# A change to a kernel

A Trainium2 kernel in Tile. Each change is traced through the code before it is run; then its result is given, and at the end why.

## The inputs

From the reference program:

~~~python
D_MODEL = 1024
BATCH = 1
SEQ = 1024
DEPTH = 2
DEC_BATCH = 8
DEC_SEQ = 16
PAST_LEN = 256
CHUNK = 64
HEAD_DIM = 64
N_A_LAYERS = DEPTH // 2
N_B_LAYERS = DEPTH - N_A_LAYERS
N_HEADS_A = 16
N_KV_A = 4
WINDOW = 128
A_BACK = WINDOW // CHUNK
N_HEADS_B = 16
B_BACK = 8
B_REACH = B_BACK * CHUNK
REL_CLIP = 128
N_BUCKETS = 32
T5_MAX_DIST = 128
D_FF = 2816
CONV_W = 3
LN_EPS = 1e-5
DEEPNORM_ALPHA = (2.0 * DEPTH) ** 0.25
DEEPNORM_BETA = (8.0 * DEPTH) ** -0.25
ATTN_SCALE = HEAD_DIM ** -0.5
NEG_INF = -1e30
kernel_name = 'yoco_streaming_swa_chunkband_encoder'
_drawn_inputs = setup_inputs
def setup_inputs(seed: int = 0) -> dict:
    key = jax.random.key(seed)
    ks = jax.random.split(key, 32)
    f32 = jnp.float32
    def nrm(k, shape, s):
        return jax.random.normal(k, shape, f32) * s
    a_rows = min(WINDOW, PAST_LEN)
    b_rows = min(B_REACH, PAST_LEN)
    beta = DEEPNORM_BETA
    return {
        'x_prompt': nrm(ks[0], (BATCH, SEQ, D_MODEL), 1.0),
        'x_sample': nrm(ks[1], (DEC_BATCH, DEC_SEQ, D_MODEL), 1.0),
        'c_prompt': nrm(ks[2], (BATCH, D_MODEL), 1.0),
        'c_sample': nrm(ks[3], (DEC_BATCH, D_MODEL), 1.0),
        'cache_a_k': nrm(ks[4], (N_A_LAYERS, DEC_BATCH, a_rows, N_KV_A, HEAD_DIM), 1.0),
        'cache_a_v': nrm(ks[5], (N_A_LAYERS, DEC_BATCH, a_rows, N_KV_A, HEAD_DIM), 1.0),
        'cache_b_k': nrm(ks[6], (DEC_BATCH, b_rows, N_HEADS_B, HEAD_DIM), 1.0),
        'cache_b_v': nrm(ks[7], (DEC_BATCH, b_rows, N_HEADS_B, HEAD_DIM), 1.0),
        'state_conv': nrm(ks[8], (DEPTH, DEC_BATCH, CONV_W - 1, 2 * D_FF), 1.0),
        'w_ada': nrm(ks[9], (DEPTH, D_MODEL, 6 * D_MODEL), 0.1 * D_MODEL ** -0.5),
        'b_ada': nrm(ks[10], (DEPTH, 6 * D_MODEL), 0.02),
        'ln_g': 1.0 + nrm(ks[11], (DEPTH, 2, D_MODEL), 0.02),
        'ln_b': nrm(ks[12], (DEPTH, 2, D_MODEL), 0.02),
        'w_qkv_a': nrm(ks[13], (N_A_LAYERS, D_MODEL, (N_HEADS_A + 2 * N_KV_A) * HEAD_DIM), D_MODEL ** -0.5),
        'w_o_a': nrm(ks[14], (N_A_LAYERS, N_HEADS_A * HEAD_DIM, D_MODEL), beta * (N_HEADS_A * HEAD_DIM) ** -0.5),
        'sinks_a': nrm(ks[15], (N_A_LAYERS, N_HEADS_A), 0.5),
        't5_table': nrm(ks[16], (N_BUCKETS, N_HEADS_A), 0.5),
        'w_ada_kv': nrm(ks[17], (D_MODEL, 2 * D_MODEL), 0.1 * D_MODEL ** -0.5),
        'b_ada_kv': nrm(ks[18], (2 * D_MODEL,), 0.02),
        'w_kv_b': nrm(ks[19], (D_MODEL, 2 * N_HEADS_B * HEAD_DIM), D_MODEL ** -0.5),
        'w_q_b': nrm(ks[20], (N_B_LAYERS, D_MODEL, N_HEADS_B * HEAD_DIM), D_MODEL ** -0.5),
        'w_o_b': nrm(ks[21], (N_B_LAYERS, N_HEADS_B * HEAD_DIM, D_MODEL), beta * (N_HEADS_B * HEAD_DIM) ** -0.5),
        'relpos_b': nrm(ks[22], (N_B_LAYERS, N_HEADS_B, 2 * REL_CLIP + 1), 0.5),
        'w_up': nrm(ks[23], (DEPTH, D_MODEL, 2 * D_FF), D_MODEL ** -0.5),
        'conv_w': nrm(ks[24], (DEPTH, CONV_W, 2 * D_FF), CONV_W ** -0.5),
        'conv_b': nrm(ks[25], (DEPTH, 2 * D_FF), 0.02),
        'w_down': nrm(ks[26], (DEPTH, D_FF, D_MODEL), beta * D_FF ** -0.5),
    }
def setup_inputs(seed=0):
    import zlib
    import numpy as np
    out = dict(_drawn_inputs(seed))
    spreads = {}
    factors = {'sinks_a': 61.937, 'relpos_b': 3.168, 'conv_b': 6.106, 't5_table': 2.885}
    for name, (base, spread) in spreads.items():
        noise = np.random.default_rng([zlib.crc32(name.encode()), seed]).standard_normal(out[name].shape)
        drawn = base * np.exp(spread * noise) if base else spread * noise
        out[name] = __import__('jax').numpy.asarray(drawn.astype(out[name].dtype))
    for name, factor in factors.items():
        out[name] = (out[name] * factor).astype(out[name].dtype)
    return out
~~~

## The kernel

This version passes the check below. Parts that the changes do not touch are left out, as marked.

~~~python
import math
from contextlib import ExitStack
import numpy as np
import concourse.bass as bass
import concourse.tile as tile
from concourse import mybir
from concourse.masks import make_identity
F32 = mybir.dt.float32
F32R = mybir.dt.float32r
AF = mybir.ActivationFunctionType
ALU = mybir.AluOpType
D = 1024
# ... lines 13 to 15 left out
NFF = 22
BLK = ((0, 384), (384, 384), (768, 384))
ALPHA = 4.0 ** 0.25
SCALE = 0.125
EPS = 1e-5
NP = (10, 6)
SB = ([0, 1, 2, 3], [0, 1, 2, 3])
TB = ([5, 6], [5, 6])
OB = ([7], [7])
LAG = (3, 2)
# ... lines 26 to 36 stand in the diff
for c in range(5):
    QAT[8 * c] = [(c + 1, None)]
    for j, k in enumerate((1, 3, 6)):
        QAT[8 * c + k] = [(c + 1, j)]
QAT.update({40: [(6, None)], 41: [(6, 0)], 43: [(6, 1)], 46: [(6, 2)], 48: [(7, None), (7, 0)], 49: [(7, 1)], 50: [(7, 2)]})
OAT = {51: (0, 1, 2), 52: (3,), 53: (4,), 54: (5,), 55: (6,)}
CAT = {52: 0, 53: 1, 54: 2, 55: 3, 56: 4, 57: 5, 58: 6}
WAT = {52: 0, 54: 1, 56: 3, 59: 2}
ITEMS = [24 + 3 * k for k in range(8)] + [51 + (3 * k) // 2 for k in range(8)]
EL = "p"
VA = (4, 5, 6, 7)
BIG = 1e30
class Ring:
    def __init__(self, items, first=()):
        self.items = items
        self.first = list(first)
        self.i = 0
    def next(self):
        if self.first:
            return self.first.pop(0)
        r = self.items[self.i % len(self.items)]
        self.i += 1
        return r
class Arena:
# ... lines 61 to 67 left out
    def ring(self, k, n):
        return Ring([self.take(n) for _ in range(k)])
# ... lines 70 to 82 left out
class Trunk:
    def __init__(self, ctx, tc, I, O):
        self.tc = tc
        self.nc = tc.nc
        self.I = I
        self.O = O
        nc = self.nc
# ... lines 90 to 106 stand in the diff
        ca = Arena(C)
        self.ident = ca.take(128)
        make_identity(nc, self.ident)
        self.adaT = ca.take(1008)
        self.lnT = ca.take(64)
        self.cT = ca.take(256)
        self.gbr = ca.ring(2, 144)
        self.sink = ca.take(18)
        self.sinkH = self.adaT[:, 992:1008]
        self.st = ca.ring(3, 12)
        self.sm = ca.ring(16, 2)
        self.PS = psp.tile([128, 8, 512], F32, name="PS")
        R = (256, 1024)
        self.kH = [dr.tile([2, R[l], 1024], F32, name=f"kH{l}") for l in range(2)]
        self.kS = [dr.tile([R[l], 128], F32, name=f"kS{l}") for l in range(2)]
        self.vH = [dr.tile([1024, R[l] // 64, 128], F32, name=f"vH{l}") for l in range(2)]
        self.vS = [dr.tile([128, R[l]], F32, name=f"vS{l}") for l in range(2)]
        self.oN = dr.tile([7, 128, 1024], F32, name="oN")
        self.oSD = dr.tile([4, 128, 128], F32, name="oSD")
        self.rD = [dr.tile([16, 1024], F32, name=f"rD{l}") for l in range(2)]
        self.xd = [dr.tile([TOK, D], F32, name=f"xd{i}") for i in range(3)]
# ... lines 128 to 133 stand in the diff
        self.ska = dr.tile([16, 128 * 384], F32, name="ska")
        self.skb = dr.tile([16, 128 * 768], F32, name="skb")
# ... lines 136 to 141 stand in the diff
        nc = self.nc
        if eng == "a":
            nc.scalar.copy(out, in_)
        elif eng == "v":
            nc.vector.tensor_copy(out, in_)
        else:
            nc.gpsimd.tensor_copy(out, in_)
    def eng(self, e):
        return self.nc.vector if e == "v" else self.nc.gpsimd
    def split(self, src, hi, lo, eh, el):
        self.copy(eh, hi, src)
        self.eng(el).tensor_sub(lo, src, hi.bitcast(F32))
    def wload(self, src, eh="a", el="p", dst=None):
        s = self.ws.next()
        self.nc.sync.dma_start(s, src)
        h, l = dst or self.wring.next()
        self.split(s, h, l, eh, el)
        self.step(self.bgrate)
        return h, l
# ... lines 161 to 172 left out
    def drain(self):
        while self.bg:
            for _ in self.bg.pop(0):
                pass
    def ada(self, gi, bank, ring=None):
        nc = self.nc
        ring = ring or self.ws
        ps = self.bank(bank)
        lead = [None] * 4
        for k in range(8):
            for hf in range(2):
                w = ring.next()
                nc.sync.dma_start(w, self.I["adaw"][gi, k, hf])
                for j in range(4):
                    with ExitStack() as es:
                        if lead[j] is not None:
                            es.enter_context(self.tc.issue_after(lead[j]))
                        if j:
                            es.enter_context(self.tc.high_priority())
                            es.enter_context(self.tc.issue_after(first))
                        mm = nc.tensor.matmul(
                            ps[32 * j : 32 * j + 32, hf * 256 : hf * 256 + 256],
                            self.cT[:, k * 32 : k * 32 + 32],
                            w[:, j * 256 : j * 256 + 256],
                            start=k == 0 and hf == 0,
                            stop=k == 7 and hf == 1,
                            tile_position=(0, 32 * j),
                            skip_group_check=True,
                        )
                    first = mm.ins if j == 0 else first
                    lead[j] = lead[j] or mm.ins
                yield
        row = ring.next()
        bsrc = self.I["adab"][gi : gi + 1, :]
        for j in range(4):
            nc.sync.dma_start(
                row[32 * j : 32 * j + 32, 512:1024].rearrange("p (h x) -> p h x", h=2),
# ... lines 210 to 212 left out
        gate = {1: (0, 0), 2: (1, 1), 5: (2, 0), 6: (3, 1)}.get(gi)
        if gate is not None:
            g, hf = gate
# ... lines 216 to 220 left out
        dst = self.adaT[:, gi * 144 : gi * 144 + 144].rearrange("p (h j i r) -> p h i j r", h=2, j=4, i=2)
        src = ps.rearrange("p (h i j r) -> p h i j r", h=2, i=2, j=4)
# ... lines 223 to 225 left out
    def affine(self, gi, v0, ln=None, e="p"):
        E = self.eng(e)
        t = self.gbr.next()
        G, B = t[:, 0:72], t[:, 72:144]
# ... lines 230 to 253 left out
    def mmT(self, w, out, s0, n):
        H = self.H
        i = 0
        for a, p in ((1, 0), (0, 1), (0, 0)):
            for k in range(8):
                mm = self.nc.tensor.matmul(
# ... lines 260 to 263 left out
    def mmX(self, out, t0, ws, kn, n):
        H = self.H
# ... lines 266 to 282 left out
    def kstore(self, l, c, bi, ps, tmp):
# ... lines 284 to 286 left out
        rows = slice(c * 128, c * 128 + 128)
        hl, t = tmp.next()
        m = min(n, 1024 - s0)
        hi, lo = hl[:, 0:m], hl[:, 384 : 384 + m]
# ... lines 291 to 302 left out
    def vproj(self, l, qs, banks, tmp, cut=NT):
        ws = [[self.wload(self.I[("wv0", "wv1")[l]][q, i]) for i in range(2)] for q in qs]
# ... lines 305 to 308 left out
    def vtile(self, l, q, t, w, banks, tmp):
        nc = self.nc
        o0 = (896, 512)[l]
        cs = slice(q * 256, q * 256 + 256)
        ps = self.bank(banks.next())
# ... lines 314 to 330 left out
    def attention(self, l, wk):
        nc, I = self.nc, self.I
# ... lines 333 to 347 left out
        x2 = Arena(self.X2)
# ... lines 349 to 375 left out
        E = self.ska if l == 0 else self.skb
# ... lines 377 to 397 left out
        self.wring = Ring(self.wslots[0:2])
# ... lines 399 to 556 left out
        def normalise(c, a, h):
            r = slice(64 * a, 64 * a + 64)
            q = slice(h * 512, h * 512 + 512)
            src = self.rD[l][2 * c + a : 2 * c + a + 1, q]
            st = nc.sync.dma_start(rb[r, :], bass.AP(src.tensor, src.offset, [[0, 64], [1, 512]]))
            self.lastdma = st.ins
            last = (c, a, h) == (7, 1, 1)
# ... lines 564 to 574 left out
        def ocast(c):
            hi, lo = oview(c)
# ... lines 577 to 607 left out
        def item_scores(x):
# ... lines 609 to 621 left out
            sm = self.sm.next()
# ... lines 623 to 653 left out
        def item_out(x):
# ... lines 655 to 672 left out
            elif l or s == 7:
                src = so if l else self.so
# ... lines 675 to 683 left out
        for c in range(8):
            for a in range(2):
                head = Head()
                head.c, head.a = c, a
                for h in range(2):
                    half = Half(c, a, h)
                    halves.append(half)
                    work += [Pair(head, g, half) for g in (2 * h, 2 * h + 1)]
        def finish(k):
            x = halves[k]
            values(x)
            if x.h:
# ... lines 696 to 698 left out
                elif l == 0 and c == 3:
# ... lines 700 to 708 left out
        items = [item(p, s) for p in range(2) for s in range(8)]
        self.wo = {}
        steps = []
        for i, x in enumerate(work):
# ... lines 713 to 716 left out
            for c, bi in QAT.get(i, ()) if l == 0 or i > 1 else ():
                if bi is None:
# ... lines 719 to 726 left out
            if not self.bg and len(sbk.items) == 4:
                sbk.items = [0, 1, 2, 3, 4]
            for _ in range(ITEMS.count(i)):
                steps += items.pop(0)
            for _ in range(min(len(steps), 1 + (len(steps) > 4) + (len(steps) > 8))):
# ... lines 732 to 738 left out
        assert not items
        for f in steps:
            f()
        sums(halves[-1])
        weigh(halves[-1])
        for k in range((len(work) - 2 - lag) // 2 + 1, len(halves)):
            finish(k)
    def kv(self, hmring):
# ... lines 747 to 753 stand in the diff
                return body[p][:, 0:1728].rearrange("p (k n) -> p k n", k=3)[:, ks, NB[n][2] : NB[n][3]]
            x = self.wslots[1][p][:, 512 : 512 + m] if n else body[p][:, 1728 : 1728 + m]
            return x.unsqueeze(1)
        T1S = F[:, 6180:8484].rearrange("p (k t i) -> p k t i", k=4, i=64)
        TT = self.tviews() + [T1]
        p1s = [F[:, 8484:8804], F[:, 8804:9060]]
        hl = [F[:, o : o + 1024].bitcast(F32R) for o in (9060, 10084)]
        hv, vv = Ring(hl), Ring([F[:, o : o + 512] for o in (11108, 11620)])
        X2 = self.X2
        last = self.wslots[2:4] + [(X2[:, o : o + 1024], X2[:, o + 1024 : o + 2048]) for o in (0, 2048)]
        def vload(ch, slots):
            return [self.wload(I["wv1"][ch, j], el="v", dst=d) for j, d in enumerate(slots)]
        def vtile(ch, t, w, bank):
            ps = self.bank(bank)
            self.mmX(ps, t * 128, w, 2, 512)
            ts = slice(t * 128, t * 128 + 128)
            if t < 8:
# ... lines 771 to 773 left out
                nc.scalar.copy(h4[:, :, 0, :], p3)
# ... lines 775 to 777 left out
                )
            if t >= 4:
                v = vv.next()
                cs = slice(ch * 512, ch * 512 + 512)
                nc.scalar.copy(v, ps)
                nc.sync.dma_start(O["vb"][t * 128 - 512 : t * 128 - 384, cs], v)
# ... lines 784 to 791 stand in the diff
        self.tsums(raws, order, T1S, TT)
        def kout(c, u):
            rows = slice(c * 128, c * 128 + 128)
            hi, lo = hl
            nc.scalar.copy(hi, u[:, 2:1026])
            nc.vector.tensor_sub(lo, u[:, 2:1026], hi.bitcast(F32))
            for x, t in enumerate((hi, lo)):
                nc.sync.dma_start(self.kH[1][x, rows, :], t.bitcast(F32))
            nc.sync.dma_start(O["kb"][rows, :], u[:, 514:1154])
            nc.sync.dma_start(self.kS[1][rows, :], u[:, 1026:1154])
        sub = Ring(self.subslots(self.wslots[0:2]).items[0:3])
        narrow = self.ws
        wide = Ring(narrow.items + [F[:, o : o + 1024] for o in (3876, 4900)])
        for m in range(4):
# ... lines 806 to 812 left out
            self.products(sa, sg, ua, ug, S, p1s, sub, TT, after, {0: "first", 3: "last"}.get(m))
            kout(2 * m, ua)
        self.ws = Ring(narrow.items + [F[:, o : o + 1024] for o in (6180, 11108)])
        w = vload(1, last)
        self.ws = narrow
        banks = Ring([6, 7, 0, 1, 2, 3, 4, 5])
        for t in range(NT):
            vtile(1, t, w, banks.next())
        self.load_hm(hmring, self.affine(4, (8, 9), 1))
    def load_hm(self, ring, aff):
        nc = self.nc
        G, B = aff
        for t in range(NT):
            s = ring.next()
            nc.sync.dma_start(s, self.hmD[t])
            s3 = s.rearrange("p (c t) -> p c t", t=128)
            if t < 8:
                for c in range(8):
                    nc.scalar.activation(s3[:, c, :], s3[:, c, :], AF.Identity, bias=B[:, c, 0:1], scale=G[:, c, 0:1])
            else:
                self.sample_affine(s3, s3, G, B, 0, 8, "v")
            sl = slice(t * 128, t * 128 + 128)
            self.split(s3, self.H[:, 0, :, sl], self.H[:, 1, :, sl], "a", "v")
    def ln_region(self):
        fa = Arena(self.F)
# ... lines 838 to 840 left out
        self.yg = y.ring(2, 384)
        self.at = y.ring(2, 384)
        for k in ("hf", "xr", "tmp"):
            setattr(self, k, fa.take(1024))
        self.E = fa.take(704)
        self.cw = fa.take(176)
        self.uo = [fa.take(198) for _ in range(2)]
        for k in ("gateS", "gateP", "lng", "lnb"):
            setattr(self, k, fa.take(1024))
        y = fa.take(1152)
        self.ya = Ring([y[:, i * 384 : i * 384 + 384] for i in range(3)])
        self.zt = fa.take(1024)
        assert fa.o <= self.NF, fa.o
    def ln_consts(self, l, i):
        self.ln_gates(l, i)
        self.ln_rows(l, i)
    def ln_gates(self, l, i):
        nc = self.nc
        g = self.gd[2 * l + i]
        nc.sync.dma_start(self.gateP, bass.AP(g.tensor, g.offset, [[0, 128], [1, D]]))
        nc.sync.dma_start(self.gateS, bass.AP(g.tensor, g.offset + D, [[D, 8], [0, 16], [1, D]]))
    def ln_rows(self, l, i):
        nc = self.nc
        ln = (2 * l + i) * 2
        for t, k in ((self.lng, ln), (self.lnb, ln + 1)):
            s = self.I["ln"][k : k + 1, :]
            nc.sync.dma_start(t, bass.AP(s.tensor, s.offset, [[0, 128], [1, D]]))
# ... lines 868 to 886 left out
    def norm_last(self, t, x, s, ydst, junk):
        nc = self.nc
        nc.vector.tensor_scalar_mul(s, s, -1.0 / D)
        rr, mm = self.sm.next(), self.sm.next()
        v, r, m = rr[:, 0:1], rr[:, 1:2], mm[:, 0:1]
        nc.scalar.activation(junk, x, AF.Square, bias=s, accum_out=v)
        nc.vector.tensor_scalar(v, v, 1.0 / D, EPS, op0=ALU.mult, op1=ALU.add)
        self.rsqrt(r, v)
        if t in VT:
            nc.vector.scalar_tensor_tensor(x, x, s, self.lng, op0=ALU.add, op1=ALU.mult)
            nc.vector.scalar_tensor_tensor(x, x, r, self.lnb, op0=ALU.mult, op1=ALU.add)
        else:
            nc.vector.tensor_mul(m, s, r)
            nc.scalar.activation(x, x, AF.Identity, bias=m, scale=r)
            nc.gpsimd.tensor_mul(x, x, self.lng)
            nc.vector.tensor_add(x, x, self.lnb)
        nc.sync.dma_start(ydst[t * 128 : t * 128 + 128, :], x)
    def norm_tail(self, t, x, xdst, aff, save, tb, eh, er, xrr, hfr, el="v", va=(), hdst=None):
        nc = self.nc
        mean, r = self.stats(x)
        nc.vector.tensor_scalar(x, x, mean, r, op0=ALU.subtract, op1=ALU.mult)
        sl = slice(t * 128, t * 128 + 128)
        if aff is not None:
            G, B = aff
            if save:
                zt = self.zt
            h3 = hfr.next().rearrange("p (c t) -> p c t", t=128)
            for hf in range(2):
                ps = self.bank(tb.next())
                for c in range(4):
                    nc.tensor.transpose(
                        ps[:, c * 128 : c * 128 + 128], x[:, (hf * 4 + c) * 128 : (hf * 4 + c) * 128 + 128], self.ident
                    )
                if t < 8:
                    for c in range(4):
                        cc = hf * 4 + c
                        src = ps[:, c * 128 : c * 128 + 128]
                        if cc in va:
                            nc.vector.tensor_scalar(
                                h3[:, cc, :], src, G[:, cc, 0:1], B[:, cc, 0:1], op0=ALU.mult, op1=ALU.add
                            )
                        else:
                            nc.scalar.activation(h3[:, cc, :], src, AF.Identity, bias=B[:, cc, 0:1], scale=G[:, cc, 0:1])
                else:
                    self.sample_affine(h3[:, hf * 4 : hf * 4 + 4, :], ps.rearrange("p (c t) -> p c t", t=128), G, B, hf * 4, 4, "v")
                if save:
                    nc.scalar.copy(zt[:, hf * 512 : hf * 512 + 512], ps)
            self.split(h3, self.H[:, 0, :, sl], self.H[:, 1, :, sl], eh, el)
            if hdst is not None:
                nc.sync.dma_start(hdst[t].rearrange("p (c t) -> p c t", t=128), h3)
            if save:
                nc.sync.dma_start(self.hmD[t], zt)
        xr = xrr.next() if xrr else x
        self.eng(er[0]).tensor_mul(xr, x, self.lng)
        self.eng(er[1]).tensor_add(xr, xr, self.lnb)
        nc.sync.dma_start(xdst[sl, :], xr)
    def sample_affine(self, dst, src, G, B, c0, nc_, e):
        E = self.eng(e)
# ... lines 945 to 951 left out
    def residual(self, t, xsrc, ring=None):
        x = (ring or self.xring).next()
        self.nc.sync.dma_start(x, xsrc[t * 128 : t * 128 + 128, :])
        return x
    def woload(self, l, i):
        X1, X2 = self.X1, self.X2
# ... lines 958 to 962 left out
    def out_proj(self, l, xsrc, xdst, aff):
        nc, I, H = self.nc, self.I, self.H
        w = [self.wo[i] if i in self.wo else self.woload(l, i) for i in range(8)]
        w0, w1 = w[0:4], w[4:8]
        self.wring = Ring(self.wslots[3:4] + self.wslots[0:3])
# ... lines 968 to 971 left out
        tb = Ring([4, 5, 6, 7])
        hfr = Ring([self.hf, self.zt])
        order = (8, 0, 1, 2, 3, 4, 5, 6, 7)
# ... lines 975 to 980 left out
        for t in order:
# ... lines 982 to 985 left out
            gate = self.gateP if t < 8 else self.gateS
            for hf in range(2):
                cs = slice(hf * 512, hf * 512 + 512)
# ... lines 989 to 991 left out
    def tsums(self, ring, order, T1S, TT):
        nc = self.nc
        E = nc.vector if len(TT) == 4 else nc.gpsimd
        for t in order:
# ... lines 996 to 998 left out
            b11, b12, b21, b22 = s4[:, 0:4, 0], s4[:, 0:4, 1], s4[:, 4:8, 0], s4[:, 4:8, 1]
# ... lines 1000 to 1007 left out
            if len(TT) == 4:
                n = t // 5
                c = slice(64 * t - 320 * n, 64 * t - 320 * n + 64)
                for ks in (slice(0, 3), slice(3, 4)):
                    hi, lo = (TT[3](p, ks, n)[:, :, c] for p in range(2))
# ... lines 1013 to 1016 left out
    def tviews(self):
        X1, X2 = self.X1, self.X2
        TT = [(X1[:, 0:2304], X1[:, 2304:4608]), (X1[:, 4608:6912], X1[:, 6912:9216]), (X2[:, 0:2304], X2[:, 2304:4608])]
        return [[x.rearrange("p (k n) -> p k n", k=4) for x in t] for t in TT]
    def products(self, sa, sg, ua, ug, S, p1s, sub, TT, after, when=None):
# ... lines 1022 to 1035 left out
        a11, a12, a21, a22 = sa[:, 0:512], sa[:, 512:1024], sg[:, 0:512], sg[:, 512:1024]
        E = nc.gpsimd
# ... lines 1038 to 1041 left out
        def read(d, a, ps, n):
# ... lines 1043 to 1045 left out
            if a is None:
                nc.scalar.copy(d, v(ps))
            else:
                nc.vector.tensor_add(d, v(ps), a if len(a.shape) == 3 else v(a))
        def evict(q, ps, n):
            p1 = p1s[n]
            a0, a1, g0, g1 = (halves(u, h, n) for u in (ua, ug) for h in range(2))
            early = when == "first"
            if q == 11:
                nc.scalar.copy(p1, ps[:, 0 : NB[n][3] - NB[n][2]])
            elif q == 21:
                read(a0, None, ps, n)
            elif q == 22:
                d = a1 if not early else p1
                read(a1, d, ps, n)
            elif q == 2:
                d = a1 if early else p1
                read(a1, d, ps, n)
            elif q == 3:
                read(g1, p1, ps, n)
            elif q == 4:
                read(g0, p1, ps, n)
            else:
                read(g1, g1, ps, n)
                if early:
                    read(a1, a1, ps, n)
        src = {11: a11, 2: S2, 21: a12, 3: S3, 1: S1, 4: a22, 22: a21}
        group = {11: 0, 21: 0, 2: 1, 3: 1, 4: 1, 1: 2, 22: 2}
        order = {None: (11, 2, 21, 3, 1, 4, 22), "first": (11, 21, 22, 2, 3, 1, 4), "last": (11, 2, 3, 1, 4, 21, 22)}[when]
        for i, q in enumerate(order):
            w = sub.next()
            self.split(src[q], *w, "a", "v")
            x = operand(q)
            start = q in (11, 2, 1) or (q == 22 and when == "first")
            for n in range(2):
                m = NB[n][3] - NB[n][2]
                ps = self.bank(2 * group[q] + n)
                c = 0
                for a, p in ((1, 0), (0, 1), (0, 0)):
                    for k in range(4):
                        self.pairmm = nc.tensor.matmul(
# ... lines 1087 to 1091 left out
                            skip_group_check=True,
                        ).ins
                        c += 1
                evict(q, ps, n)
            after(i, q)
    def subslots(self, ws):
        return Ring([tuple(w[i][:, h * 512 : h * 512 + 512] for i in range(2)) for w in ws for h in range(2)])
    def ffn(self, l, xsrc, xdst, affs):
        nc, I, O, H, F = self.nc, self.I, self.O, self.H, self.F
        nc.sync.dma_start(self.cw, I["cw"][l])
        cw = self.cw.rearrange("p (c w) -> p c w", w=4)
        E4 = self.E.rearrange("p (c s q) -> p c s q", c=44, s=8)
        st = F[:, 10492 : 10492 + 704]
        nc.sync.dma_start(st, I["sc"][l])
        s4 = st.rearrange("p (c s q) -> p c s q", c=44, s=8)
        t1 = F[:, 11196 : 11196 + 352].rearrange("p (c s) -> p c s", s=8)
        def wb(i):
            return cw[:, :, i : i + 1].to_broadcast([128, 44, 8])
        g = nc.gpsimd
        g.tensor_mul(E4[:, :, :, 0], s4[:, :, :, 0], wb(0))
# ... lines 1112 to 1118 stand in the diff
        T1S = F[:, 2706 : 2706 + 2304].rearrange("p (k t i) -> p k t i", k=4, i=64)
        TT = self.tviews()
        wide = Ring(self.ws.items + [F[:, 11644:12668], F[:, 8700:9724]])
        narrow = self.ws
        ub = Ring([0, 1, 2, 3, 6, 7])
        UB = ((0, 384), (380, 388), (764, 388))
        def tapper(cc):
            def tap(o, u, i):
                nc.vector.scalar_tensor_tensor(o, u, cw[:, cc, i : i + 1], o, op0=ALU.mult, op1=ALU.add)
# ... lines 1128 to 1134 left out
        def rows(j, gg, src):
            uo = self.uo[gg].rearrange("p (j s r) -> p j s r", s=9, r=2)
            nc.scalar.copy(uo[:, j % 11], src.rearrange("p (s q) -> p s q", q=16)[:, :, 0:2])
            if j % 11 == 10:
                nc.sync.dma_start(O["conv"][l, gg, j // 11], self.uo[gg])
        def conv_block(ps, j, gg, bi, y):
# ... lines 1141 to 1143 left out
            nc.scalar.activation(
                y, ps[:, off : off + 384], AF.Identity, bias=cw[:, cc, 3:4], scale=cw[:, cc, 2:3]
# ... lines 1146 to 1149 left out
            elif bi == 1:
                tap(y, ps[:, 3:387], 1)
                tap(y, ps[:, 2:386], 0)
            else:
# ... lines 1154 to 1156 left out
                rows(j, gg, ps[:, 258:402])
        def conv_row(u, j, gg, y):
            cc = j + 22 * gg
            tap = tapper(cc)
            nc.scalar.activation(y, u[:, 2:1154], AF.Identity, bias=cw[:, cc, 3:4], scale=cw[:, cc, 2:3])
            tap(y[:, 0:1024], u[:, 1:1025], 1)
            tap(y[:, 0:1024], u[:, 0:1024], 0)
            samples(y[:, 1024:1152], u[:, 1026:1154], cc, tap)
            rows(j, gg, u[:, 1024:1168])
# ... lines 1166 to 1174 stand in the diff
                    ps = self.bank(ub.next())
# ... lines 1176 to 1182 stand in the diff
            nc.sync.dma_start(sg, I["wup"][l, j + 22])
            ua, ug = us.next(), us.next()
            y = []
# ... lines 1186 to 1200 stand in the diff
        self.tsums(Ring([F[:, 1536:2560], F[:, 8700:9724], F[:, 11644:12668]]), (0, 1, 2, 3, 4, 8, 5, 6, 7), T1S, TT)
        for u in us.items:
            nc.gpsimd.memset(u[:, 0:2], 0.0)
        for j in range(NPL, NFF):
            spair(j)
            if l == 0 and j == 2:
                self.tables_b(self.ws.next())
            if l == 0 and 3 <= j < 19:
                with self.tc.issue_after(self.pairmm):
# ... lines 1210 to 1312 stand in the diff
        f = self.F[:, 8192:9216]
        nc.sync.dma_start(f[0:32, 0:384], I["onehot"])
        nc.sync.dma_start(f[0:32, 384:400], I["t5"])
        ps = self.bank(6)
        nc.tensor.matmul(ps[0:16, 0:384], f[0:32, 384:400], f[0:32, 0:384], start=True, stop=True)
        nc.vector.tensor_scalar_mul(f[0:16, 400:784], ps[0:16, 0:384], -1.0)
        nc.sync.dma_start(self.ea, f[0:16, 400:784])
    def tables_b(self, t):
        nc, I = self.nc, self.I
# ... lines 1322 to 1326 left out
    def skew_b(self, h):
        src = self.eb[h : h + 1, :]
        self.nc.sync.dma_start(
            self.skb[h : h + 1, :].rearrange("h (q w) -> h q w", w=768),
            bass.AP(src.tensor, src.offset, [[768, 1], [0, 128], [1, 768]]),
        )
    def skew(self, l):
        e, sk, w = ((self.ea, self.ska, 384), (self.eb, self.skb, 768))[l]
        src = e[0:1, :]
        self.nc.sync.dma_start(
            sk.rearrange("h (q w) -> h q w", w=w), bass.AP(src.tensor, src.offset, [[w, 16], [0, 128], [1, w]])
        )
    def load(self, dst, src):
        self.tc.keep_in_program_order(self.nc.sync.dma_start(dst, src))
    def ada_half(self, h, bank, ring, row, t):
        nc = self.nc
        ps = self.bank(bank)
        for k in range(8):
            w = ring.next()
# ... lines 1346 to 1356 left out
        with self.tc.high_priority():
            nc.vector.tensor_add(row[:, 0:256], ps[:, 0:256], row[:, 256:512])
            for i in range(2):
                nc.tensor.transpose(ps[:, i * 128 : i * 128 + 128], row[:, i * 128 : i * 128 + 128], self.ident)
            dst = self.adaT[:, 0:144].rearrange("p (w h c i r) -> p h i w c r", w=2, h=2, c=2, i=2)
            src = ps[:, 0:256].rearrange("p (i w c r) -> p i w c r", i=2, w=2, c=2)
            for i in range(2):
                nc.vector.tensor_copy(dst[:, h, i], src[:, i, :, :, 0:9])
            c = slice(36 * h, 36 * h + 36)
            nc.vector.tensor_scalar_add(t[:, c], self.adaT[:, 72 + 36 * h : 72 + 36 * h + 36], 1.0)
            nc.vector.tensor_copy(t[:, 72 + 36 * h : 72 + 36 * h + 36], self.adaT[:, c])
    def first_h(self, t, x3, bi, h):
        nc = self.nc
        G, B = (t[:, o : o + 72].rearrange("p (c r) -> p c r", r=9) for o in (0, 72))
# ... lines 1371 to 1373 left out
        if n > m:
            xm = x3[:, c0 : c0 + 4, m:n]
            self.sample_affine(xm, xm, G, B, c0, 4, "p")
        for c in range(c0, c0 + 4):
            nc.scalar.activation(x3[:, c, 0:m], x3[:, c, 0:m], AF.Identity, bias=B[:, c, 0:1], scale=G[:, c, 0:1])
            self.split(x3[:, c, :], self.H[:, 0, c, s0 : s0 + n], self.H[:, 1, c, s0 : s0 + n], "v", "v")
    def opening(self):
        nc, I = self.nc, self.I
        ct = self.F[:, 12288:12544]
        nc.sync.dma_start(ct, I["cT"])
        row = [self.F[:, 10240 + 512 * h : 10752 + 512 * h] for h in range(2)]
        ring = Ring([self.F[:, i * 1024 : i * 1024 + 1024] for i in range(10)])
# ... lines 1386 to 1389 left out
        nc.scalar.activation(c3, s3, AF.Exp, scale=-1.0)
# ... lines 1391 to 1434 left out
    def build(self):
        nc, I, O = self.nc, self.I, self.O
# ... lines 1437 to 1442 left out
        aff = self.affine(0, (3, 4), 0)
# ... lines 1444 to 1469 left out
def layout(x):
# ... lines 1471 to 1473 left out
    rows = np.concatenate([g["x_prompt"][0], g["x_sample"].reshape(128, D)], 0)
# ... lines 1475 to 1545 left out
def kernel(**inputs):
# ... lines 1547 to 1551 left out
    I = {
# ... lines 1553 to 1555 left out
    O = {k: nc.dram_tensor(f"out_{k}_dram", s, F32, kind="ExternalOutput").ap() for k, s in OUTS.items()}
# ... lines 1557 to 1560 left out
~~~

## The check

Each version is built for the chip and then run in the instruction-level simulator with its race detector on. The run must end, and the outputs must be finite and agree with the reference within bounds. A version can fail by a data race, a semaphore race, a deadlock, NaN or inf, wrong values, a read of memory that it has not written, or a refusal by the build. The simulator fills memory that was never written with NaN and refuses most reads of bytes that still belong to an earlier tile. Tile gives a tile its slot at its first write; tiles of one tag take their slots in the order in which the code first writes them, while other ready work may be reordered; a deadlock over slots is found when the kernel is built.

## Change 1, to the kernel above

~~~diff
--- before.py
+++ after.py
@@ -26,11 +26,10 @@
 VT = (0, 3, 6, 7)
 NB = ((0, 5, 0, 320), (5, 9, 320, 576))
 LV = ((0, 1, 2, 8, 3, 4, 5, 6, 7), (0, 1, 2, 6, 7, 8, 3, 4, 5))
-GR = ((0, 1, 2), (6, 7, 8), (3, 4, 5))
-GB = ((6, 7, 0, 1, 2, 3), (4, 5, 6, 7, 0, 1), (2, 3, 4, 5, 6, 7))
-TBG = ((2, 3), (0, 1), (0, 1))
+NK = NFF // 2
 NPL = 2
 KEEP = (4, 6)
+TAILS = ({2: 8, 6: 0, 10: 1}, {2: 2, 4: 3})
 BGA = 0.6
 BGF = 1.3
 QAT = {}
@@ -90,17 +89,20 @@
         mem = ctx.enter_context(tc.tile_pool(name="mem", bufs=1))
         psp = ctx.enter_context(tc.tile_pool(name="psp", bufs=1, space=bass.MemoryType.PSUM))
         dr = ctx.enter_context(tc.tile_pool(name="dr", bufs=1, space=bass.MemoryType.DRAM))
+        self.x2p = ctx.enter_context(tc.tile_pool(name="x2p", bufs=1))
+        self.w0p = ctx.enter_context(tc.tile_pool(name="w0p", bufs=1))
         self.x1p = ctx.enter_context(tc.tile_pool(name="x1p", bufs=1))
         self.H = mem.tile([128, 2, 8, TOK], F32R, name="H")
-        NW = 4
+        NW = 3
         wh = mem.tile([128, NW, 1024], F32R, name="wh")
         wl = mem.tile([128, NW, 1024], F32R, name="wl")
         ws = mem.tile([128, 2, 1024], F32, name="ws")
-        self.wslots = [(wh[:, i], wl[:, i]) for i in range(NW)]
+        self.wslots = [None] + [(wh[:, i], wl[:, i]) for i in range(NW)]
         self.w2 = (wh, wl)
+        self.take_w0(F32R)
         self.wring = Ring(self.wslots)
         self.ws = Ring([ws[:, i] for i in range(2)])
-        self.X2 = mem.tile([128, 4608], F32R, name="X2")
+        self.X2 = self.x2p.tile([128, 4608], F32R, name="x2r", tag="x2")
         self.NF = 12672
         self.F = mem.tile([128, self.NF], F32, name="F")
         C = mem.tile([128, 1830], F32, name="C")
@@ -128,6 +130,8 @@
         self.hmD = dr.tile([NT, 128, 1024], F32, name="hmD")
         self.hD = dr.tile([NT, 128, 1024], F32, name="hD")
         self.actD = dr.tile([NFF, 128, TOK], F32, name="actD")
+        self.actS = dr.tile([NK, 2, 128, 1024], F32, name="actS")
+        self.wT = [dr.tile([NK, 2, 128, 1024], F32, name=f"wT{l}") for l in range(2)]
         self.gd = dr.tile([4, 9, D], F32, name="gd")
         self.ea = dr.tile([16, 384], F32, name="ea")
         self.eb = dr.tile([16, 768], F32, name="eb")
@@ -136,6 +140,11 @@
         self.bg = []
         self.bgacc = 0
         self.items = []
+    def take_w0(self, dt):
+        t = self.w0p.tile([128, 2048], dt, name="w0r" if dt == F32R else "w0f", tag="w0")
+        self.w0 = (t[:, 0:1024], t[:, 1024:2048])
+        if dt == F32R:
+            self.wslots[0] = self.w0
     def bank(self, i):
         return self.PS[:, i]
     def copy(self, eng, out, in_):
@@ -747,7 +756,7 @@
         nc, I, O, H, F = self.nc, self.I, self.O, self.H, self.F
         S = [F[:, o : o + 512] for o in (0, 512, 1024)]
         us = Ring([F[:, o : o + 1170] for o in (1536, 2706)])
-        body = [self.w2[a][:, 2:4].rearrange("p s c -> p (s c)") for a in range(2)]
+        body = [self.w2[a][:, 1:3].rearrange("p s c -> p (s c)") for a in range(2)]
         def T1(p, ks, n):
             m = NB[n][3] - NB[n][2]
             if ks.start < 3:
@@ -784,8 +793,8 @@
                 if t == 8:
                     nc.sync.dma_start(self.vS[1][:, cs], v)
         w = vload(0, self.wslots)
-        banks = Ring([2, 3, 4, 5, 6, 7])
-        order = (0, 1, 2, 6, 7, 8, 3, 4, 5)
+        banks = Ring([5, 6, 7, 0, 1, 2])
+        order = (0, 1, 2, 3, 8, 4, 5, 6, 7)
         raws = Ring([F[:, o : o + 1024] for o in (1536, 2560, 3876, 4900)])
         for t in order:
             vtile(0, t, w, banks.next())
@@ -1112,7 +1121,8 @@
         g.tensor_mul(t1, s4[:, :, :, 1], wb(1))
         g.tensor_add(E4[:, :, :, 0], E4[:, :, :, 0], t1)
         g.tensor_mul(E4[:, :, :, 1], s4[:, :, :, 1], wb(0))
-        ys = Ring([F[:, o : o + 1152] for o in (10492, 6396, 7548)])
+        yact = F[:, 10492:11644]
+        ygate = [F[:, o : o + 1152] for o in (6396, 7548)]
         us = Ring([F[:, o : o + 1170] for o in (1536, 2706, 3876)])
         S1, S2, S3 = [F[:, o : o + 512] for o in (0, 512, 1024)]
         p1s = [F[:, 9724:10044], F[:, 10044:10300]]
@@ -1166,9 +1176,35 @@
         def gated(j, ya, yg):
             nc.scalar.activation(yg, yg, AF.Gelu_apprx_tanh)
             nc.gpsimd.tensor_mul(yg, yg, ya)
-            nc.sync.dma_start(self.actD[j], yg)
+            if j % 2:
+                nc.sync.dma_start(self.actD[j], yg)
+                self.pend.append(j // 2)
+            else:
+                for r in (slice(0, 512), slice(1024, 1152)):
+                    nc.sync.dma_start(self.actD[j][:, r], yg[:, r])
+        def act_sums():
+            for m in self.pend:
+                a11, a21 = ygate[0][:, 0:512], ygate[0][:, 512:1024]
+                a12, a22 = ygate[1][:, 0:512], ygate[1][:, 512:1024]
+                nc.gpsimd.tensor_add(a22, a21, a22)
+                nc.gpsimd.tensor_sub(a21, a11, a21)
+                nc.gpsimd.tensor_sub(a11, a22, a11)
+                nc.gpsimd.tensor_sub(a12, a12, a11)
+                for i in range(2):
+                    nc.sync.dma_start(self.actS[m, i], ygate[i][:, 0:1024])
+            self.pend = []
+        def weight_sums(m):
+            b11, b12, b21, b22 = (t[:, o : o + 512] for t in self.w0 for o in (0, 512))
+            for i in range(2):
+                nc.sync.dma_start(self.w0[i], I["wdn"][l, 2 * m + i])
+            nc.gpsimd.tensor_sub(b11, b12, b11)
+            nc.gpsimd.tensor_sub(b12, b22, b12)
+            nc.gpsimd.tensor_sub(b22, b22, b11)
+            nc.gpsimd.tensor_sub(b21, b22, b21)
+            for i in range(2):
+                nc.sync.dma_start(self.wT[l][m, i], self.w0[i])
         def plain(j):
-            y = [ys.next(), ys.next()]
+            y = [yact, ygate[j % 2]]
             for gg in range(2):
                 w = self.wload(I["wup"][l, j + 22 * gg])
                 for bi, (s0, n) in enumerate(UB):
@@ -1176,7 +1212,7 @@
                     self.mmT(w, ps, s0, n)
                     conv_block(ps, j, gg, bi, y[gg][:, bi * 384 : bi * 384 + 384])
             gated(j, *y)
-        sub = self.subslots(self.wslots)
+        sub = self.subslots(self.wslots[1:4])
         def spair(j):
             sa, sg = self.ws.next(), self.ws.next()
             nc.sync.dma_start(sa, I["wup"][l, j])
@@ -1186,15 +1222,22 @@
             def after(i, q):
                 if i % 2 == 0:
                     self.step(1)
+                if i == 1:
+                    act_sums()
+                if i == 2 and j in wsum:
+                    weight_sums(wsum.index(j))
                 if q == 4:
-                    y.append(ys.next())
+                    y.append(ygate[j % 2])
                     conv_row(ug, j, 1, y[0])
             self.products(sa, sg, ua, ug, (S1, S2, S3), p1s, sub, TT, after, "first" if j == NPL else None)
-            ya = ys.next()
+            ya = yact
             conv_row(ua, j, 0, ya)
             gated(j, ya, y[0])
+        self.pend = []
+        wsum = [2, 3] + list(range(4, NFF - 1, 2))
         for j in range(NPL):
             plain(j)
+        self.take_w0(F32)
         self.ws = wide
         if l == 0:
             self.bg = [self.ada(g, 7, wide) for g in (3, 4, 5, 6)]
@@ -1210,103 +1253,174 @@
                     self.skew_b(j - 3)
         self.drain()
         self.ws = narrow
-        self.down(l, xsrc, xdst, affs)
-    def down(self, l, xsrc, xdst, affs):
-        nc, I, F = self.nc, self.I, self.F
-        z = Ring([F[:, o : o + 1024] for o in (1152, 2176, 3200)])
-        self.hf = F[:, 4224:5248]
-        self.zt = F[:, 5248:6272]
+        self.down(l, xsrc, xdst, affs, act_sums)
+    def down(self, l, xsrc, xdst, affs, act_sums):
+        nc, I, F, H = self.nc, self.I, self.F, self.H
+        ws = self.wslots
+        def quad(x):
+            return [x[:, i * 512 : i * 512 + 512] for i in range(4)]
+        X2 = self.x2p.tile([128, 4608], F32, name="x2f", tag="x2")
+        q5, u4 = quad(F[:, 0:2048]), quad(F[:, 2048:4096])
+        c11, p1 = quad(X2[:, 0:2048]), quad(X2[:, 2048:4096])
+        cs = [self.w0[0][:, o : o + 512] for o in (0, 512)]
+        self.hf = F[:, 5120:6144]
         self.gateS, self.gateP = F[:, 6272:7296], F[:, 7296:8320]
-        xr = Ring([F[:, o : o + 1024] for o in ((8320, 9344) if l else (8320,))])
-        spare = F[:, 9344:10368]
+        xr, self.zt = Ring([F[:, 8320:9344]]), F[:, 9344:10368]
         self.lng, self.lnb = F[:, 10368:11392], F[:, 11392:12416]
         narrow = self.ws
-        slots = narrow.items + [F[:, 0:1024]]
-        self.ws = Ring(slots + [self.hf if l else spare], slots + [F[:, 11644:12668], F[:, 8700:9724]])
-        acts = Ring([(self.X1[:, i * 768 : i * 768 + 384], self.X1[:, i * 768 + 384 : i * 768 + 768]) for i in range(6)])
-        ws = self.wslots
-        order = [ws[2], ws[3], ws[0], ws[1]] + [tuple(self.X1[:, o + 1024 * a : o + 1024 * a + 1024] for a in range(2)) for o in (4608, 6656)]
-        if l == 0:
-            order += [(self.X2[:, o : o + 1024], self.X2[:, o + 1024 : o + 2048]) for o in (0, 2048)]
-        else:
-            order += [tuple(self.H[:, a, 0:8, :].rearrange("p c t -> p (c t)")[:, i * 1024 : i * 1024 + 1024] for a in range(2)) for i in range(6)]
-        self.wring = Ring(order)
-        hfr, hfe, zts = Ring([self.hf]), Ring([self.hf, F[:, 0:1024]]), Ring([self.zt, spare])
-        aff = None
-        def fetch(j, t0):
-            w = self.wload(I["wdn"][l, j])
-            hi, lo = acts.next()
+        z = Ring([F[:, 4096:5120]] + narrow.items[0 : 1 + l])
+        raws = [w[:, i * 512 : i * 512 + 512] for w in [self.w0[1]] + narrow.items for i in range(2)]
+        early = Ring(raws + [F[:, o : o + 512] for o in (0, 512, 1024)])
+        late = Ring(raws)
+        subs = self.subslots(ws[1:4])
+        X1 = self.X1
+        acts = Ring([(X1[:, o : o + 640], X1[:, o + 640 : o + 1280]) for o in range(0, 8960, 1280)])
+        hfr = Ring([self.hf])
+        wdn, wT, actD, actS = I["wdn"][l], self.wT[l], self.actD, self.actS
+        lo_half, hi_half = slice(0, 512), slice(512, 1024)
+        def weight(src, ring=None):
+            hi, lo = subs.next()
+            raw = ring.next() if ring else lo.bitcast(F32)
+            nc.sync.dma_start(raw, src)
+            self.split(raw, hi, lo, "a", "v")
+            return hi, lo
+        def act(src, sample=None):
+            n = 512 if sample is None else 640
+            hi, lo = (t[:, 0:n] for t in acts.next())
             raw = lo.bitcast(F32)
-            nc.sync.dma_start(raw, self.actD[j][:, t0 * 128 : t0 * 128 + 384])
-            self.copy("a", hi, raw)
-            nc.vector.tensor_sub(lo, raw, hi.bitcast(F32))
-            return w, (hi, lo)
-        def mm(j, w, a, gi, i):
-            for hf in range(2):
-                ps = self.bank(GB[gi][2 * i + hf])
-                for c, (p, q) in enumerate(((1, 0), (0, 1), (0, 0))):
-                    self.downmm = nc.tensor.matmul(
-                        ps,
-                        a[p][:, i * 128 : i * 128 + 128],
-                        w[q][:, hf * 512 : hf * 512 + 512],
-                        start=j == 0 and c == 0,
-                        stop=j == NFF - 1 and c == 2,
-                    ).ins
-        def evict(t, gi, i):
+            nc.sync.dma_start(raw[:, 0:512], src)
+            if sample is not None:
+                nc.sync.dma_start(raw[:, 512:640], sample)
+            self.split(raw, hi, lo, "a", "v")
+            return hi, lo
+        def mm(ps, a, i, w, first, last):
+            for c, (p, q) in enumerate(((1, 0), (0, 1), (0, 0))):
+                self.downmm = nc.tensor.matmul(
+                    ps,
+                    a[p][:, i * 128 : i * 128 + 128],
+                    w[q],
+                    start=first and c == 0,
+                    stop=last and c == 2,
+                    skip_group_check=True,
+                ).ins
+        def prompt(j, n):
+            return actD[j][:, n]
+        def sample(j):
+            return actD[j][:, 1024:1152]
+        def fetch(q, m):
+            e, o = 2 * m, 2 * m + 1
+            w2 = None
+            if q == 1:
+                a, w = act(prompt(e, lo_half), sample(e)), weight(wdn[e][:, lo_half], early)
+            elif q == 2:
+                a, w = act(prompt(o, lo_half), sample(o)), weight(wdn[o][:, lo_half], early)
+            elif q == 5:
+                a, w = act(actS[m, 1][:, hi_half]), weight(wT[m, 0][:, lo_half])
+            elif q == 6:
+                a, w = act(actS[m, 0][:, lo_half], sample(e)), weight(wT[m, 1][:, hi_half])
+                w2 = weight(wdn[e][:, hi_half], late)
+            elif q == 3:
+                a, w = act(actS[m, 1][:, lo_half], sample(o)), weight(wdn[o][:, hi_half], late)
+            elif q == 7:
+                a, w = act(actS[m, 0][:, hi_half]), weight(wT[m, 0][:, hi_half])
+            else:
+                a, w = act(prompt(o, hi_half)), weight(wT[m, 1][:, lo_half])
+            return a, w, w2 or w
+        def product(q, banks, bs=None, new=True, keep=0, hook=None):
+            for m in range(NK - keep):
+                a, w, w2 = fetch(q, m)
+                for i in range(4):
+                    mm(self.bank(banks[i]), a, i, w, new and m == 0, m == NK - 1)
+                if bs is not None:
+                    mm(self.bank(bs), a, 4, w2, q in (1, 6) and m == 0, q in (2, 3) and m == NK - 1)
+                if hook:
+                    hook(m)
+        def gate(dst, src, t, hf):
+            g = (self.gateP if t < 8 else self.gateS)[:, hf * 512 : hf * 512 + 512]
+            nc.vector.tensor_mul(dst, src, g)
+        def tail(t):
+            if t == 8:
+                parts = cs
+            elif t < 4:
+                parts = [c11[t], p1[t]]
+                gate(p1[t], p1[t], t, 1)
+            else:
+                parts = [q5[t - 4], u4[t - 4]]
             row = z.next()
-            gate = self.gateP if t < 8 else self.gateS
+            x = self.residual(t, xsrc, xr)
+            sm = self.sm.next()
+            if l:
+                nc.scalar.mul(x, x, ALPHA)
             for hf in range(2):
                 n = slice(hf * 512, hf * 512 + 512)
-                nc.vector.tensor_mul(row[:, n], self.bank(GB[gi][2 * i + hf]), gate[:, n])
-            return row
-        def tail(t, gi, row):
-            x = self.residual(t, xsrc, xr)
-            if l == 0:
-                nc.vector.scalar_tensor_tensor(row, x, ALPHA, row, op0=ALU.mult, op1=ALU.add)
-                if gi == 2:
-                    self.zt = zts.next()
-                self.norm_tail(t, row, xdst, aff, True, Ring(TBG[gi]), "a", "vv", None, (hfr, hfr, hfe)[gi], EL, VA, self.hD)
-                return
-            sm = self.sm.next()
-            nc.scalar.mul(x, x, ALPHA)
-            for hf in range(2):
-                n = slice(hf * 512, hf * 512 + 512)
-                nc.vector.tensor_tensor_reduce(
-                    out=row[:, n],
-                    in0=x[:, n],
-                    in1=row[:, n],
-                    scale=1.0,
-                    scalar=sm[:, 0:1] if hf else 0.0,
-                    op0=ALU.add,
-                    op1=ALU.add,
-                    accum_out=sm[:, hf : hf + 1],
-                )
-            self.norm_last(t, row, sm[:, 1:2], xdst, self.zt)
-        for gi, g in enumerate(GR):
-            keep = KEEP[l] if gi == 2 else 0
-            for j in range(NFF - keep):
-                w, a = fetch(j, g[0])
-                for i in range(3):
-                    mm(j, w, a, gi, i)
-                if gi == 0 and j == 8:
-                    with self.tc.issue_after(self.downmm):
-                        self.ln_gates(l, 1)
-                        self.ln_rows(l, 1)
-            if gi == 0:
-                aff = affs()
-            kept = [(j, *fetch(j, g[0])) for j in range(NFF - keep, NFF)]
-            rows = []
-            for i, t in enumerate(g):
-                for j, w, a in kept:
-                    mm(j, w, a, gi, i)
-                if kept:
-                    tail(t, gi, evict(t, gi, i))
+                if l:
+                    nc.vector.tensor_tensor_reduce(
+                        out=row[:, n],
+                        in0=x[:, n],
+                        in1=parts[hf],
+                        scale=1.0,
+                        scalar=sm[:, 0:1] if hf else 0.0,
+                        op0=ALU.add,
+                        op1=ALU.add,
+                        accum_out=sm[:, hf : hf + 1],
+                    )
                 else:
-                    rows.append(evict(t, gi, i))
-            for t, row in zip(g, rows):
-                tail(t, gi, row)
+                    nc.vector.scalar_tensor_tensor(row[:, n], x[:, n], ALPHA, parts[hf], op0=ALU.mult, op1=ALU.add)
+            if l:
+                self.norm_last(t, row, sm[:, 1:2], xdst, self.zt)
+            else:
+                tb = Ring([3, 4]) if 4 <= t < 8 else Ring([5, 6])
+                self.norm_tail(t, row, xdst, aff, True, tb, "a", "vv", None, hfr, EL, VA, self.hD)
+        A, B = (0, 1, 2, 3), (5, 6, 7, 0)
+        def start(m):
+            if m == 2:
+                act_sums()
+            if m == 6:
+                with self.tc.issue_after(self.downmm):
+                    self.ln_gates(l, 1)
+                    self.ln_rows(l, 1)
+        product(1, A, 4, hook=start)
+        aff = affs()
+        for i in range(4):
+            nc.scalar.copy(p1[i], self.bank(A[i]))
+        product(2, A, 4, new=False)
+        for i in range(4):
+            gate(c11[i], self.bank(A[i]), i, 0)
+        gate(cs[0], self.bank(4), 8, 0)
+        product(5, B)
+        for i in range(4):
+            nc.scalar.copy(q5[i], self.bank(B[i]))
+        product(6, B, 4, new=False)
+        for i in range(4):
+            nc.vector.tensor_add(u4[i], self.bank(B[i]), p1[i])
+        product(3, B, 4, new=False)
+        for i in range(4):
+            nc.vector.tensor_add(p1[i], self.bank(B[i]), p1[i])
+        gate(cs[1], self.bank(4), 8, 1)
+        def tails(k):
+            def hook(m):
+                if m in TAILS[k]:
+                    tail(TAILS[k][m])
+            return hook
+        C, E = (1, 2, 3, 4), (7, 0, 1, 2)
+        product(7, C, hook=tails(0))
+        for i in range(4):
+            nc.vector.tensor_add(u4[i], self.bank(C[i]), u4[i])
+            nc.vector.tensor_sub(q5[i], u4[i], q5[i])
+            gate(u4[i], u4[i], 4 + i, 1)
+        keep = KEEP[l]
+        product(4, E, keep=keep, hook=tails(1))
+        kept = [(m, fetch(4, m)) for m in range(NK - keep, NK)]
+        for i in range(4):
+            for m, (a, w, _) in kept:
+                mm(self.bank(E[i]), a, i, w, False, m == NK - 1)
+            nc.vector.tensor_sub(q5[i], q5[i], self.bank(E[i]))
+            gate(q5[i], q5[i], 4 + i, 0)
+            tail(4 + i)
         self.ws = narrow
         if not l:
+            self.X2 = self.x2p.tile([128, 4608], F32R, name="x2r", tag="x2")
+            self.take_w0(F32R)
             self.wring = Ring(ws)
     def tables(self):
         nc, I = self.nc, self.I
~~~

### Trace

1. The diff in order.
 - Constants: `GR/GB/TBG` go; `NK = 11` and `TAILS` arrive.
 - Pools: `x2p` and `w0p`, one slot each. `NW` 4→3, `wslots[0]` becomes a view of tag `w0`, X2 becomes tag `x2`.
 - DRAM: `actS`, `wT`.
 - `take_w0` retakes w0 as F32 or F32R.
 - kv: `body` slots 1:3, new bank ring, new order.
 - ffn: fixed `yact`/`ygate`, split `actD` stores, `act_sums`, `weight_sums`, `subslots(wslots[1:4])`.
 - `down`: rewritten as seven products over banks 0 to 7, with F, X2, X1, w0 and the narrow slots.

2. Space. wh and wl lose 1024 columns each (8192 bytes together); w0 adds 2048 × 4 = 8192. X2 keeps 4608 × 4 bytes. Net growth is zero.

3. kv `body`. Previously wh[2:4] were `wslots[2:4]`. Now `wslots = [w0, wh0, wh1, wh2]`, so wh[1:3] is again `wslots[2:4]`, and `wslots[1]` is wh0. `last = self.wslots[2:4]` matches. The same aliasing holds.

4. Does a stale w0 view survive a retake? `take_w0(F32)` runs after `plain(0)` and `plain(1)`, the last users of `wring`. `spair` uses `self.wslots[1:4]`, `down` uses `ws[1:4]`, and the background ada uses `wide`. After down(0), `take_w0(F32R)` rewrites `wslots[0]`, then `Ring(ws)` is built on that same list. The F32 tile's first write, in `weight_sums(0)`, comes after every printed access of the old one, so the release can be reached.

5. X2. The F32R tile is read by `products` through `tviews`, last at j=21. `x2f` is first written by `nc.scalar.copy(p1[i], ...)` after product 1. Its last readers are tails 0 to 3. `self.X2` is then replaced, and kv reads `self.X2` afresh. No slot cycle appears.

6. Activation sums. Even j writes `ygate[0]`, odd j `ygate[1]`. gated(1) sets pend=[0]; spair(2) at i=1 calls `act_sums` while `ygate[0]` is rewritten only at q==4 (i=6 in "first", i=5 otherwise). spair(3) finds pend empty. Middle: gated(11) → pend=[5], consumed in spair(12). Last: gated(21) → pend=[10], consumed at m==2 of product 1. Does something overwrite F 6396:8700 in between? tsums rings are 1536, 8700 and 11644; `wide` is 11644, 8700 and narrow; p1s is 9724. `gateS` at 6272 is loaded at m==6, after m==2. The data survive.

7. Formulas. a22 = A21+A22 = S1; a21 = A11−A21 = S3; a11 = S1−A11 = S2; a12 = A12−S2 = S4. So `actS[m,0]` = [S2|S3] and `actS[m,1]` = [S4|S1]. Weights: b11 = B12−B11 = T1; b12 = B22−B12 = T3; b22 = B22−T1 = T2; b21 = T2−B21 = T4. So `wT[m,0]` = [T1|T3] and `wT[m,1]` = [T4|T2]. In place, each operand is read before it is overwritten.

8. Are all eleven `wT` blocks written? `wsum` = 2, 3, 4, 6, …, 20 is 2 + 9 = 11 entries, indices 0 to 10, all below 22. First read is product 5, later in the program.

9. `fetch`: q1 A11·B11; q2 A12·B21; q5 S1·T1; q6 S2·T2; q3 S4·B22; q7 S3·T3; q4 A22·T4. The unwritten columns 512:1024 of even `actD` are a candidate unwritten read. Even j is read only with `lo_half` and `sample`; the `hi_half` read in q4 is odd, stored whole. It closes.

10. Combination. Banks A: P1, copied to p1, then P1+P2 = C11. Banks B: P5 copied to q5, then P5+P6, u4 = that + P1; then +P3, p1 = P1+P6+P5+P3 = C12. Banks C: P7; u4 += P7 = C22; q5 = u4−P5 = U3; banks E give q5−P4 = C21. Parts are [C11, C12] for t<4 and [C21, C22] for t = 4 to 7, each gated once.

11. Written bits. Product 2 has `new=False`, so no start: the Trainium skill's PSUM page says a matmul without first_mm adds where the bit is set and that ACT/DVE accesses do not change bits. The copies are reads only, so the addition continues. Bank 4 starts at q=1 m=0, ends at q=2 m=10, is gated into cs[0], restarts at q=6 m=0 and ends at q=3. In q6 the sample uses `w2 = wdn[e][:, hi_half]`; in q3 `w2 or w` is B22. Right halves. No other start touches bank 4 between.

12. Bank reuse. B uses bank 0, read as A[0] by the gate earlier. C is 1 to 4, tails 8, 0, 1 transpose into 5 and 6. E is 7, 0, 1, 2, tails 2, 3 use 5 and 6, tails 4 to 7 use 3 and 4. The open accumulation banks never meet a transpose. Tile orders the engines on a shared bank.

13. Slots. acts: 7 × 1280 = 8960 ≤ 9216. subs: 3 × 2 = 6. Kept is 4 (l=0) or 6 (l=1); `fetch(4, m)` takes one sub and one act, so 6 fit exactly and 7 acts suffice. TAILS[1] keys 2 and 4 lie inside range(7) and range(5).

14. SBUF overlaps. q5 F 0:2048, u4 2048:4096, z 4096:5120, hf 5120:6144, gates 6272:8320, xr 8320:9344, zt 9344:10368, ln 10368:12416. `early` uses F 0:1536 only in products 1 and 2; q5 is written after product 5. cs is w0[0], raws take w0[1]. `late` raws in narrow items end with product 3; z uses them only in tails from product 7 on. Disjoint, or ordered by Tile.

15. Legality. Vector adds and subtractions take at most one PSUM input each. GpSimd sums have SBUF operands only, and output is F32. Matmul operands hi/lo are written by `split`, a rounding copy and a subtraction, after the raw DMA into `lo.bitcast(F32)`.

16. kv order. order (0,1,2,3,8,4,…) is still a permutation of nine; six banks rotate, 5,6,7,0,1,2. It only permutes independent tiles; the left-out lines of `tsums` take t from it.

17. Does one extra Strassen level spoil accuracy? Operands remain hi/lo pairs with three cross terms; sums are fp32 of a few terms. Small growth.

18. Weighing. No fault was followed to a failure. The riskiest access is the partly stored even `actD` beside the in-place `act_sums`; it closes by `prompt(e, lo_half)` and by the call at i==1 before q==4. The residue is hidden users of `w2` or stale slots. The forecast is a pass.

Verdict before the run: it passes the check (chance of passing: 85 in 100).

### Result

The version passed the check.

## Why change 1 passed

A near version produced NaN or inf:

~~~text
NonfiniteError: hmD_100 has 131072 nan elements, 100%
~~~

From that version to this one:

~~~diff
--- before.py
+++ after.py
@@ -30,5 +30,5 @@
 NPL = 2
 KEEP = (4, 6)
-TAILS = ({2: 8, 6: 0, 10: 1}, {3: 2, 7: 3})
+TAILS = ({2: 8, 6: 0, 10: 1}, {2: 2, 4: 3})
 BGA = 0.6
 BGF = 1.3
~~~

The easiest break is a scheduled tail that never runs. `tail` is the only place where `down` stores a row tile, and tiles 2 and 3 are reached only through `hook` in `product(4, E, keep=keep, hook=tails(1))`. That loop is `for m in range(NK - keep)`. With `NK` = 11 and `KEEP = (4, 6)`, m runs 0 to 6 in layer 0 and 0 to 4 in layer 1. The loop over kept products calls no hook, and `if m in TAILS[k]` ignores a key that is never reached.

This version's `{2: 2, 4: 3}` has both keys below 5, so both layers run both tails. In the first table, keys 2, 6 and 10 lie inside product 7's range of 11.

The near version had `{3: 2, 7: 3}`. Key 3 is reached in both layers and key 7 in neither, so `tail(3)` was skipped. In layer 0 that omits `nc.sync.dma_start(self.hmD[t], zt)` for t = 3, and `load_hm` later reads every `self.hmD[t]`. The message's 131072 elements are 128 × 1024, exactly one such tile, all NaN. It prints no index; slot 3 is likely, from the code. The rule comes from the code's loop bounds plus the check's NaN fill of unwritten memory.

On a chip. No chip run of this version is shown, and a pass in the simulator leaves that open.

The trace in hindsight. The forecast was right. Step 13 decided it: "TAILS[1] keys 2 and 4 lie inside range(7) and range(5)". That closes the risk the near version hit, although step 18 named the half-stored `actD` as riskiest instead.

Step 15 is false where it says operands are split "after the raw DMA into `lo.bitcast(F32)`". With a `ring` argument, `weight` loads into `ring.next()`; this covers the `wdn` weights of products 1, 2 and 3 and the `w2` of product 6.

Step 16 rested on left-out lines of `tsums`. Step 17 estimated the accuracy without a number. The pass settles both for this check, along with step 4's slot retakes.

To carry over. When work is hung on loop indices through a table, compare every key with the shortest trip count of that loop in every layer, here `NK - KEEP[l]`, because an unreached key silently drops the stores it was to trigger.
